# Reordering the kernel tail (which token tile is summed ahead, residual matmuls, warm-up matmuls, row read-back order) and one weight load in the mixer's sync queue

A Trainium2 kernel in raw Bass, reviewed for correctness before it was run.

## The reference

~~~python
import math
import jax, jax.numpy as jnp
from jax import lax
import numpy as np
D_MODEL = 1024
BATCH = 1
SEQ = 512
DEPTH = 1
CHUNK = 64
N_META = 16
D_CONV = D_MODEL // 4
CONV_WIDTH = 31
N_Q_HEADS = 8
N_KV_HEADS = 2
HEAD_DIM = 64
D_ATTN = N_Q_HEADS * HEAD_DIM
D_KV = N_KV_HEADS * HEAD_DIM
WINDOW = 128
N_PREV_CHUNKS = WINDOW // CHUNK - 1
N_HGRN_HEADS = 4
HGRN_DIM = 64
D_HGRN = N_HGRN_HEADS * HGRN_DIM
D_MIX = D_CONV + D_ATTN + D_HGRN
IN_SPLITS = (2 * D_CONV, D_ATTN, D_KV, D_KV, D_HGRN, D_HGRN, D_HGRN, D_HGRN)
D_IN_PROJ = 2 * D_CONV + D_ATTN + 2 * D_KV + 4 * D_HGRN
N_GROUPS = 4
EXPERTS_PER_GROUP = 8
N_EXPERTS = N_GROUPS * EXPERTS_PER_GROUP
TOP_K = 2
D_EXPERT = D_MODEL // 4
EPS = 1e-6
kernel_name = "hymba_chunked_conv_swa_hgrn2_hmoe"
def _rmsnorm(x, g):
    xf = x.astype(jnp.float32)
    y = xf * lax.rsqrt(jnp.mean(xf * xf, axis=-1, keepdims=True) + EPS)
    return (y * g.astype(jnp.float32)).astype(x.dtype)
def _split_cols(u):
    pts = [int(p) for p in np.cumsum(np.array(IN_SPLITS))[:-1]]
    return jnp.split(u, pts, axis=-1)
def _alibi_slopes(n_heads):
    return jnp.exp2(-8.0 * (jnp.arange(n_heads, dtype=jnp.float32) + 1.0) / n_heads)
def _conformer_conv(u, dw_w, dw_b, ln_g, ln_b):
    a, gate = jnp.split(u, 2, axis=-1)
    h = a * jax.nn.sigmoid(gate)
    h = lax.conv_general_dilated(
        h, dw_w[:, None, :].astype(h.dtype), window_strides=(1,),
        padding=[(CONV_WIDTH - 1, 0)],
        dimension_numbers=('NWC', 'WIO', 'NWC'), feature_group_count=D_CONV)
    hf = (h + dw_b).astype(jnp.float32)
    mu = jnp.mean(hf, axis=-1, keepdims=True)
    var = jnp.mean(jnp.square(hf - mu), axis=-1, keepdims=True)
    hf = (hf - mu) * lax.rsqrt(var + EPS) * ln_g.astype(jnp.float32) + ln_b.astype(jnp.float32)
    return jax.nn.silu(hf).astype(u.dtype)
def _sink_attention(q, k, v, bias, valid, sinks):
    s = jnp.einsum('...ikgd,...jkd->...kgij', q, k).astype(jnp.float32) * (HEAD_DIM ** -0.5)
    s = jnp.where(valid, s + bias, -jnp.inf)
    sink = jnp.broadcast_to(sinks.astype(jnp.float32)[:, :, None, None], s.shape[:-1] + (1,))
    p = jax.nn.softmax(jnp.concatenate([s, sink], axis=-1), axis=-1)[..., :-1]
    return jnp.einsum('...kgij,...jkd->...ikgd', p.astype(v.dtype), v)
def _swa_mixer(q, k, v, sinks):
    B, L, _ = q.shape
    G = N_Q_HEADS // N_KV_HEADS
    q = q.reshape(B, L, N_KV_HEADS, G, HEAD_DIM)
    k = k.reshape(B, L, N_KV_HEADS, HEAD_DIM)
    v = v.reshape(B, L, N_KV_HEADS, HEAD_DIM)
    slopes = _alibi_slopes(N_Q_HEADS).reshape(N_KV_HEADS, G)
    sinks = sinks.reshape(N_KV_HEADS, G)
    qm, km, vm = q[:, :N_META], k[:, :N_META], v[:, :N_META]
    pm = jnp.arange(N_META)
    dist_m = jnp.abs(pm[:, None] - pm[None, :]).astype(jnp.float32)
    out_m = _sink_attention(qm, km, vm, -slopes[:, :, None, None] * dist_m, True, sinks)
    nc = (L - N_META) // CHUNK
    qr = q[:, N_META:].reshape(B, nc, CHUNK, N_KV_HEADS, G, HEAD_DIM)
    kr = k[:, N_META:].reshape(B, nc, CHUNK, N_KV_HEADS, HEAD_DIM)
    vr = v[:, N_META:].reshape(B, nc, CHUNK, N_KV_HEADS, HEAD_DIM)
    def shift(a, p):
        return jnp.pad(a, ((0, 0), (p, 0), (0, 0), (0, 0), (0, 0)))[:, :nc]
    prevs = list(range(N_PREV_CHUNKS, 0, -1))
    kb = jnp.concatenate([jnp.broadcast_to(km[:, None], (B, nc, N_META, N_KV_HEADS, HEAD_DIM))]
                         + [shift(kr, p) for p in prevs] + [kr], axis=2)
    vb = jnp.concatenate([jnp.broadcast_to(vm[:, None], (B, nc, N_META, N_KV_HEADS, HEAD_DIM))]
                         + [shift(vr, p) for p in prevs] + [vr], axis=2)
    c = jnp.arange(nc)[:, None]
    j = jnp.arange(CHUNK)[None, :]
    qpos = N_META + c * CHUNK + j
    kpos = jnp.concatenate([jnp.broadcast_to(pm[None], (nc, N_META))]
                           + [N_META + (c - p) * CHUNK + j for p in prevs] + [qpos], axis=1)
    kvalid = jnp.concatenate([jnp.ones((nc, N_META), bool)]
                             + [jnp.broadcast_to(c >= p, (nc, CHUNK)) for p in prevs]
                             + [jnp.ones((nc, CHUNK), bool)], axis=1)
    dist = jnp.abs(qpos[:, :, None] - kpos[:, None, :]).astype(jnp.float32)
    bias = -slopes[None, :, :, None, None] * dist[:, None, None]
    out_r = _sink_attention(qr, kb, vb, bias, kvalid[:, None, None, None, :], sinks)
    return jnp.concatenate([out_m.reshape(B, N_META, D_ATTN),
                            out_r.reshape(B, nc * CHUNK, D_ATTN)], axis=1)
def _hgrn2_chunk_step(S, inp):
    q, k, v, g = inp
    b = jnp.cumsum(g, axis=2)
    causal = jnp.tril(jnp.ones((CHUNK, CHUNK), bool))[:, :, None]
    decay = jnp.exp(jnp.where(causal, b[:, :, :, None, :] - b[:, :, None, :, :], -jnp.inf))
    A = jnp.einsum('bhtd,bhsd,bhtsd->bhts', q, k, decay)
    o = jnp.einsum('bhtd,bhde->bhte', q * jnp.exp(b), S) + jnp.einsum('bhts,bhse->bhte', A, v)
    b_last = b[:, :, -1:, :]
    S_new = jnp.exp(b_last[:, :, 0])[..., None] * S + jnp.einsum('bhsd,bhse->bhde', k * jnp.exp(b_last - b), v)
    return S_new, o
def _hgrn2_mixer(q, f_logit, i_in, g_out, lb, norm_g):
    B, L, _ = q.shape
    H, dk = N_HGRN_HEADS, HGRN_DIM
    f32 = jnp.float32
    qf = jax.nn.silu(q.astype(f32))
    z = f_logit.astype(f32)
    log_f = jnp.logaddexp(jnp.log(lb), jnp.log1p(-lb) + jax.nn.log_sigmoid(z))
    kf = (1.0 - lb) * jax.nn.sigmoid(-z)
    vf = i_in.astype(f32)
    pad = (-L) % CHUNK
    n = (L + pad) // CHUNK
    def to_chunks(a):
        a = jnp.pad(a, ((0, 0), (pad, 0), (0, 0)))
        return a.reshape(B, n, CHUNK, H, dk).transpose(1, 0, 3, 2, 4)
    S0 = jnp.zeros((B, H, dk, dk), f32)
    _, o = lax.scan(_hgrn2_chunk_step, S0, (to_chunks(qf), to_chunks(kf), to_chunks(vf), to_chunks(log_f)))
    o = o.transpose(1, 0, 3, 2, 4).reshape(B, n * CHUNK, H, dk)[:, pad:]
    o = o * lax.rsqrt(jnp.mean(o * o, axis=-1, keepdims=True) + EPS) * norm_g.astype(f32).reshape(H, dk)
    o = o.reshape(B, L, D_HGRN) * jax.nn.silu(g_out.astype(f32))
    return o.astype(q.dtype)
def _hier_moe(h, w_rg, b_rg, w_re, b_re, w_gate, w_up, w_down):
    B, L, D = h.shape
    f32 = jnp.float32
    x = h.reshape(-1, D)
    N = x.shape[0]
    p_group = jax.nn.softmax((x @ w_rg).astype(f32) + b_rg.astype(f32), axis=-1)
    g_w, g_idx = lax.top_k(p_group, 1)
    e_logits = ((x @ w_re).astype(f32) + b_re.astype(f32)).reshape(N, N_GROUPS, EXPERTS_PER_GROUP)
    e_logits = jnp.take_along_axis(
        e_logits, jnp.broadcast_to(g_idx[:, :, None], (N, 1, EXPERTS_PER_GROUP)), axis=1)[:, 0]
    p_exp = jax.nn.softmax(e_logits, axis=-1)
    e_w, e_idx = lax.top_k(p_exp, TOP_K)
    e_w = e_w / jnp.sum(e_w, axis=-1, keepdims=True)
    comb = jnp.sum(jax.nn.one_hot(e_idx, EXPERTS_PER_GROUP, dtype=f32) * e_w[..., None], axis=1) * g_w
    comb = jax.nn.one_hot(g_idx[:, 0], N_GROUPS, dtype=f32)[:, :, None] * comb[:, None, :]
    wg = w_gate.reshape(N_GROUPS, EXPERTS_PER_GROUP, D, D_EXPERT)
    wu = w_up.reshape(N_GROUPS, EXPERTS_PER_GROUP, D, D_EXPERT)
    wd = w_down.reshape(N_GROUPS, EXPERTS_PER_GROUP, D_EXPERT, D)
    y = jnp.zeros((N, D), f32)
    for grp in range(N_GROUPS):
        act = jax.nn.silu(jnp.einsum('nd,edf->nef', x, wg[grp])) * jnp.einsum('nd,edf->nef', x, wu[grp])
        act = act * comb[:, grp, :, None].astype(act.dtype)
        y = y + jnp.einsum('nef,efd->nd', act, wd[grp]).astype(f32)
    return y.reshape(B, L, D).astype(h.dtype)
def setup_inputs(seed: int = 0) -> dict:
    key = jax.random.key(seed)
    ks = jax.random.split(key, 24)
    def n(k, shape, scale):
        return scale * jax.random.normal(k, shape, jnp.float32)
    return {
        "x": n(ks[0], (BATCH, SEQ, D_MODEL), 1.0),
        "meta_tokens": n(ks[1], (N_META, D_MODEL), 1.0),
        "mix_norm": 1.0 + n(ks[2], (DEPTH, D_MODEL), 0.02),
        "w_in": n(ks[3], (DEPTH, D_MODEL, D_IN_PROJ), D_MODEL ** -0.5),
        "conv_dw_w": n(ks[4], (DEPTH, CONV_WIDTH, D_CONV), CONV_WIDTH ** -0.5),
        "conv_dw_b": n(ks[5], (DEPTH, D_CONV), 0.02),
        "conv_ln_g": 1.0 + n(ks[6], (DEPTH, D_CONV), 0.02),
        "conv_ln_b": n(ks[7], (DEPTH, D_CONV), 0.02),
        "attn_sinks": n(ks[8], (DEPTH, N_Q_HEADS), 0.5),
        "hgrn_lb_logits": n(ks[9], (DEPTH, D_HGRN), 0.5),
        "hgrn_norm_g": 1.0 + n(ks[10], (DEPTH, D_HGRN), 0.02),
        "w_out": n(ks[11], (DEPTH, D_MIX, D_MODEL), D_MIX ** -0.5),
        "ffn_norm": 1.0 + n(ks[12], (DEPTH, D_MODEL), 0.02),
        "w_router_group": n(ks[13], (DEPTH, D_MODEL, N_GROUPS), D_MODEL ** -0.5),
        "b_router_group": n(ks[14], (DEPTH, N_GROUPS), 0.01),
        "w_router_expert": n(ks[15], (DEPTH, D_MODEL, N_EXPERTS), D_MODEL ** -0.5),
        "b_router_expert": n(ks[16], (DEPTH, N_EXPERTS), 0.01),
        "w_exp_gate": n(ks[17], (DEPTH, N_EXPERTS, D_MODEL, D_EXPERT), D_MODEL ** -0.5),
        "w_exp_up": n(ks[18], (DEPTH, N_EXPERTS, D_MODEL, D_EXPERT), D_MODEL ** -0.5),
        "w_exp_down": n(ks[19], (DEPTH, N_EXPERTS, D_EXPERT, D_MODEL), D_EXPERT ** -0.5),
        "final_norm": 1.0 + n(ks[20], (D_MODEL,), 0.02),
    }
def reference(x, meta_tokens, mix_norm, w_in, conv_dw_w, conv_dw_b, conv_ln_g, conv_ln_b,
              attn_sinks, hgrn_lb_logits, hgrn_norm_g, w_out, ffn_norm, w_router_group,
              b_router_group, w_router_expert, b_router_expert, w_exp_gate, w_exp_up,
              w_exp_down, final_norm):
    B = x.shape[0]
    h_res = jnp.concatenate([jnp.broadcast_to(meta_tokens[None].astype(x.dtype), (B, N_META, D_MODEL)), x], axis=1)
    lbs = jnp.cumsum(jax.nn.softmax(hgrn_lb_logits.astype(jnp.float32), axis=0), axis=0)
    lbs = lbs - lbs[0]
    for l in range(DEPTH):
        h = _rmsnorm(h_res, mix_norm[l])
        u = h @ w_in[l]
        u_conv, q_a, k_a, v_a, q_h, f_h, i_h, g_h = _split_cols(u)
        y_conv = _conformer_conv(u_conv, conv_dw_w[l], conv_dw_b[l], conv_ln_g[l], conv_ln_b[l])
        y_attn = _swa_mixer(q_a, k_a, v_a, attn_sinks[l])
        y_hgrn = _hgrn2_mixer(q_h, f_h, i_h, g_h, lbs[l], hgrn_norm_g[l])
        h_res = h_res + jnp.concatenate([y_conv, y_attn, y_hgrn], axis=-1) @ w_out[l]
        h_res = h_res + _hier_moe(_rmsnorm(h_res, ffn_norm[l]), w_router_group[l], b_router_group[l],
                                  w_router_expert[l], b_router_expert[l], w_exp_gate[l],
                                  w_exp_up[l], w_exp_down[l])
    return _rmsnorm(h_res, final_norm)[:, N_META:]
_drawn_inputs = setup_inputs
def setup_inputs(seed=0):
    import zlib
    import numpy as np
    out = dict(_drawn_inputs(seed))
    spreads = {}
    factors = {'conv_ln_g': 9.369,
     'conv_ln_b': 3.949,
     'attn_sinks': 15.319,
     'hgrn_norm_g': 11.845,
     'b_router_group': 11.442,
     'b_router_expert': 12.745,
     'final_norm': 8.67,
     'ffn_norm': 2.673}
    for name, (base, spread) in spreads.items():
        noise = np.random.default_rng([zlib.crc32(name.encode()), seed]).standard_normal(out[name].shape)
        drawn = base * np.exp(spread * noise) if base else spread * noise
        out[name] = __import__('jax').numpy.asarray(drawn.astype(out[name].dtype))
    for name, factor in factors.items():
        out[name] = (out[name] * factor).astype(out[name].dtype)
    return out
~~~

## The kernel before

This version passed the check below.

Parts that the change does not touch are left out, as marked.

~~~python
import numpy as np
import concourse.bass as bass
from concourse import mybir
from collections import namedtuple
from contextlib import ExitStack
F32 = mybir.dt.float32
I32 = mybir.dt.int32
U32 = mybir.dt.uint32
ALU = mybir.AluOpType
ACT = mybir.ActivationFunctionType
AX = mybir.AxisListType.X
P = 128
D = 1024
KT = D // P
SEQ = 512
NT = SEQ // P
META = 16
CHUNK = 64
NC_ = SEQ // CHUNK
TAPS = 31
HD = 64
NQ, NKV = 8, 2
NE, NG, EPG = 32, 4, 8
DE = 256
EPS = 1e-6
LEVELS = (32, 16, 8, 4, 2, 1)
BC = 64
XS = 2
RING = 7
SLOTS = 4
HELD = RING - SLOTS
HEAVY, MID = 4, 10
AT_MID = RING + HEAVY
AT_LIGHT = AT_MID + MID - HELD
LIGHT = NE - AT_LIGHT
MID_COL = HEAVY
LIGHT_COL = MID_COL + MID // 2
MID_LESS = 2 * (AT_MID - HELD) - 4 * MID_COL - AT_LIGHT + 4 * LIGHT_COL
HEAVY_LESS = 2 * RING + 2 * MID_COL - AT_MID + HELD
assert MID_LESS == AT_LIGHT
ET = NT - 1
EARLY = SLOTS // 2
AT_REST = LIGHT_COL + -(-LIGHT // 4)
AT_REST += AT_REST % 2
REST = (range(0, SLOTS),)
COLUMNS = AT_REST + len(REST)
MORE = NE
NCOL = COLUMNS + MORE
ROWS_A, ROWS_B = 64, 32
# ... lines 50 to 62 left out
PLAN = rows_plan()
AT_ONCE = 3
ORDER = [(0, 0), (0, 1), (1, 0), (1, 1), (2, 0), (1, 2), (1, 3), (2, 1)]
ORDER += [(i, n) for i in range(AT_ONCE, len(PLAN)) for n in range(len(PLAN[i][2]))]
assert sorted(ORDER) == [(i, n) for i, c in enumerate(PLAN) for n in range(len(c[2]))]
USE = []
# ... lines 69 to 73 left out
BLOCKS = []
# ... lines 75 to 77 left out
LAST_OF = [max(n for n, k in enumerate(BLOCKS) if k.s == s) for s in range(NE)]
END_OF = [max(n for n, k in enumerate(BLOCKS) if k.i == i) for i in range(len(PLAN))]
AHEAD = 4
TURNED_IN = {1: 1, 3: 2}
TURNED_IN.update({END_OF[i - 1]: i for i in range(AT_ONCE, len(PLAN))})
assert all(b < min(n for n, k in enumerate(BLOCKS) if k.i == i) and (i < 2 or b > END_OF[i - 2]) for b, i in TURNED_IN.items())
KIND = [k for k, _, _ in PLAN]
LAST = len(PLAN) - 1
LAST_ROWS = max(row + size for _, row, size in PLAN[LAST][2])
OWN = len(BLOCKS) - len(PLAN[LAST][2])
MIX_AT = 18
GAIN_AT = 32
GAIN_AFTER = min(i for i, n in enumerate(END_OF) if n >= MIX_AT + NT)
GATHERED = [i for i, k in enumerate(KIND) if k != "picked"]
PICKED = KIND.index("picked")
# ... lines 93 to 96 left out
FROM_END = slice(1, 3)
assert PLAN[PICKED][1] % 2 == 0
FAR = 8192
NEG = -1.0e30
C_A, C_GATE, C_Q, C_K, C_V = 0, 256, 512, 1024, 1152
C_HQ, C_HF, C_HI, C_HG = 1280, 1536, 1792, 2048
D_IN = 2304
K_ID = 0
K_ONE = K_ID + P
K_EPS = K_ONE + P
K_FIRST = K_EPS + 1
K_TRI = K_FIRST
K_MEAN = K_TRI + P
K_HEAD = K_MEAN + P
K_RESET = K_HEAD + P
K_MASK = K_RESET + SEQ
K_DIST = K_MASK + (len(LEVELS) + 1) * CHUNK
DW = CHUNK + META + P
K_IOTA = K_DIST + NT * DW
K_TOK = K_IOTA + P
K_KEY = K_TOK + NT
K_KEYC = K_KEY + NE
K_ALL = K_KEYC + 1
K_DEAD = K_MASK
FAST = ("a", "hq", "hf", "hg", "q0", "q1")
P1, P6, P5, P2, P7, P3, P4 = range(7)
U2, S15, C22, C12, C21 = range(5)
FAST_COL = {"a": C_A, "hq": C_HQ, "hf": C_HF, "hg": C_HG, "q0": C_Q, "q1": C_Q + 2 * P}
FAST_BANKS = {"a": (4, 5, 6), "hq": (0, 1, 2), "hf": (4, 5, 6), "hg": (0, 1, 2), "q0": (4, 3, 2), "q1": (4, 5, 6)}
EDGE = META + 2 * P
KH = KT // 2
# ... lines 128 to 161 left out
def trunk(nc, x, w_in, attn_sinks, w_out, ffn_norm, w_router_group, b_router_group, w_router_expert,
          b_router_expert, final_norm, w_exp, turned, params, table, normed, expert_out, resid, out):
    ctx = ExitStack()
    with ctx:
        def sb(name, shape, dt=F32, of=ctx):
            return of.enter_context(nc.sbuf_tensor(name, shape, dt))
        def sem(name):
            return ctx.enter_context(nc.semaphore(name))
        bank_pair = [ctx.enter_context(nc.psum_tensor(f"bank_pair{i}", [P, 1024], F32)) for i in range(4)]
# ... lines 171 to 196 left out
        TT = META + SEQ
# ... lines 198 to 200 left out
        KW = META + P
        PIECE = KT * DE
# ... lines 203 to 208 left out
        PARTS = 3 * KH * P
# ... lines 210 to 247 left out
        A = hgrn_cols[2].rearrange("p (c t) -> p c t", c=2)
# ... lines 249 to 262 left out
        SCORES_AT = 8
        MEANS_AT = 1
        SQUARES_AT = 4
        NORM_AT = 8
        LAST_PART_AT = 10
        ADD_AT = (5, 11)
        TURN_BANK = {(0, 0): 0, (0, 1): 1, (1, 0): 2, (1, 1): 3, (2, 0): 5, (2, 1): 6, (3, 0): 3, (3, 1): 5}
# ... lines 270 to 301 left out
        JUNK = NT * 2 * D
# ... lines 303 to 311 left out
        NR = NG + NE
# ... lines 313 to 385 left out
        PROD = ["gate0", "gate1", "k", "v0", "v1", "v2", "v3", "vm"]
        COL = {"gate0": C_GATE, "gate1": C_GATE + P, "k": C_K}
        LOADS = [(C_A, 256), (C_K, 256), (C_HQ, 256), (C_HF, 256), (C_HG, 256), (C_Q, 512), (C_HI, 256)]
        LOAD_OF = {"a": 0, "k": 1, "hq": 2, "hf": 3, "hg": 4, "q": 5, "v": 6}
        GATE_KS = (slice(0, 2), slice(2, 4), slice(4, 8))
        EVAC = ["k", "gate0", "gate1", *PROD[3:]]
# ... lines 392 to 395 left out
        HALF = TT // 2
        BANKS = {"gate0": (0, 1), "gate1": (2, 3), "k": (6, 7), "v0": (0,), "v1": (1,), "v2": (2,), "v3": (3,), "vm": (4,)}
# ... lines 398 to 433 left out
        def load_gate_up(sp, of, slot, d):
            sp.dma_start(gate_up_of_slot[slot], of(w_exp)[:, PIECE:]).then_inc(d, 16)
        def load_down(sp, of, slot, d):
            sp.dma_start(down_of_slot[slot], of(w_exp)[:, 0:PIECE]).then_inc(d, 16)
        def mixer_sync(sp):
# ... lines 439 to 451 left out
            for i, (c0, n) in enumerate(LOADS):
                sp.dma_start(w_in_sb[:, :, c0:c0 + n], w_v[:, :, c0:c0 + n]).then_inc(d_win[i], 16)
                if i == len(LOADS) - 1:
                    sp.dma_start(cst[:, K_FIRST:], table[:, K_FIRST:]).then_inc(d_rest, 16)
            wo_v = w_out[0].rearrange("(k p) n -> p k n", p=P)
# ... lines 457 to 462 left out
            sp.dma_start(kept[:, :].rearrange("p (j d) -> p j d", j=ET), x[0, 0:ET * P, :].rearrange("(j p) d -> p j d", p=P)).then_inc(d_resid, 16)
            sp.dma_start(xr[ET], x[0, ET * P:, :]).then_inc(d_resid, 16)
            w_out_in(1)
            def of(s_):
# ... lines 467 to 469 left out
            load_gate_up(sp, of(2), 2, d_gu[2])
            load_down(sp, of(2), 2, d_dn[2])
            load_gate_up(sp, of(3), 3, d_gu[3])
            load_down(sp, of(3), 3, d_dn[3])
            load_down(sp, of(1), 1, d_dn[1])
            load_down(sp, of(4), 4, d_dn[4])
            sp.wait_ge(d_gu[2], 16)
            for k in range(2):
                sp.dma_start(expert_out[k * SEQ:(k + 1) * SEQ, :].rearrange("(p j) d -> p (j d)", p=P),
                             slot_of[2][:, PIECE:3 * PIECE]).then_inc(d_fill, 16)
            sp.wait_ge(y_a, 2 * NT)
            load_gate_up(sp, of(1), 1, d_gu[1])
            sp.wait_ge(wr_ready, 1)
            load_gate_up(sp, of(4), 4, d_gu[4])
            sp.wait_ge(oproj, 2 * NT - 1)
            load_down(sp, of(5), 5, d_dn[5])
            load_gate(sp, of(5), 5, d_gu[5])
            sp.wait_ge(h2_done, 2 * NT)
            sp.dma_start(resid[ET * P:, :], xr[ET]).then_inc(d_spill, 16)
            sp.wait_ge(oproj, 2 * NT)
            load_down(sp, of(0), 0, d_dn[0])
            load_up(sp, of(5), 5, d_gu[5])
            sp.wait_ge(d_norm, 16 * ET)
            load_down(sp, of(RING - 1), RING - 1, d_dn[RING - 1])
            sp.wait_ge(d_spill, 16)
            sp.wait_ge(xf_ready, NT)
            load_gate_up(sp, of(6), 6, d_gu[6])
        def mixer_scalar(act):
            an = [0]
            def step(ins):
                an[0] += 1
                ins.then_inc(a_step, 1)
                act.wait_ge(a_step, an[0])
            act.dma_start(cols[:, :], params).then_inc(d_par, 16)
            act.dma_start(cst[:, 0:K_FIRST], table[:, 0:K_FIRST]).then_inc(d_cst, 16)
            act.preload_act_table_set("natural_log_exp_and_others")
# ... lines 506 to 626 left out
            act.wait_ge(conv_means, 2)
            act.wait_ge(lev_w, len(LEVELS))
            step(nc.scalar.activation(ed[0][:, 0, :], bank[7][:, :], ACT.Ln, bias=eps))
            nc.scalar.activation(ed[0][:, 0, :], ed[0][:, 0, :], ACT.Exp, scale=-0.5).then_inc(conv_factor, 1)
# ... lines 631 to 685 left out
            U = 2 * NT
# ... lines 687 to 720 left out
        def mixer_vector(dve):
# ... lines 722 to 730 left out
            V = nc.vector
# ... lines 732 to 1114 left out
            U = 2 * NT
# ... lines 1116 to 1233 left out
            def places():
# ... lines 1235 to 1263 left out
                dve.wait_ge(picked_rows, 2)
                dve.wait_ge(d_norm, 16 * NT)
                for k in range(2):
                    for j in range(0, NT, 2):
# ... lines 1268 to 1307 left out
        def mixer_tensor(pe):
            T = nc.tensor
# ... lines 1310 to 1428 left out
            def conv_sums():
                pe.wait_ge(conv_done, 3)
                pe.wait_ge(d_rest, 16)
                T.matmul(bank[7][:, :], mean, osq[:, 0, :], start=True, stop=True).then_inc(conv_means, 1)
            def conv_squares():
                pe.wait_ge(conv_factor, 2)
                T.matmul(bank[7][:, :], mean, osq[:, 0, :], start=True, stop=True).then_inc(conv_means, 1)
            def scores(u):
                p, g, i = u // 2, u % 2, u % 2
# ... lines 1438 to 1494 left out
            def hgrn_means(ti):
                pe.wait_ge(osq_done, ti + 1)
                pe.wait_ge(o_taken, ti + 1)
                T.matmul(bank[7][:, :], cst[:, K_HEAD:K_HEAD + P], qf[:, ti, :], start=True, stop=True).then_inc(ms_done, 1)
            def turn(u):
                pe.wait_ge(p_ready, u + 1)
# ... lines 1501 to 1544 left out
            def router_turn(j, n):
                pe.wait_ge(h2_done, 2 * j + n + 1)
                for k in range(4):
                    ins = T.transpose(bank[TURN_BANK[j, n]][:, k * P:(k + 1) * P], xr[j][:, (4 * n + k) * P:(4 * n + k + 1) * P], ident)
                ins.then_inc(xfT, 1)
            def router(j, out_b, ks):
# ... lines 1551 to 1562 left out
            U = 2 * NT
# ... lines 1564 to 1587 left out
            def early_ranks():
                pe.wait_ge(picks, ET)
                o = bank[1]
                T.matmul(o[:, 0:3 * NE], tri, both[:, 0:3, :], start=True, stop=False)
                T.matmul(o[:, NE:3 * NE], ones, both[:, 0:2, :], start=False, stop=False)
                T.matmul(o[:, 2 * NE:3 * NE], ones, both[:, 0, :], start=False, stop=True).then_inc(ranks, 1)
            def early_lists():
                pe.wait_ge(match, 1)
                vals = early_val.rearrange("p k j n -> p (k j) n")
                for i in range(2 * ET):
                    for n in range(2):
                        T.matmul(bank[2][n * ROWS_A:(n + 1) * ROWS_A, 0:EARLY], early_slot[:, i, :], vals[:, i, n::2],
                                 start=(i == 0), stop=(i == 2 * ET - 1))
                T.matmul(bank[2][:, EARLY:EARLY + SLOTS], ones, sum3[:, 0:SLOTS], start=True, stop=True).then_inc(slots, 1)
            tri, ones = cst[:, K_TRI:K_TRI + P], cst[:, K_ONE:K_ONE + P]
            router_of(0)
# ... lines 1604 to 1620 left out
        def mixer_gpsimd(pool):
            Q = nc.gpsimd
            Q.dma_start(sink[:, :], attn_sinks.to_broadcast([P, NQ])).then_inc(d_sink, 16)
            pool.wait_ge(product, 1)
            Q.dma_start(rbias[:, 0:NG], b_router_group[0:1, :].to_broadcast([P, NG])).then_inc(d_rt, 16)
            Q.dma_start(rbias[:, NG:], b_router_expert[0:1, :].to_broadcast([P, NE])).then_inc(d_rt, 16)
            pool.wait_ge(g_used, 2 * (len(LEVELS) + 1))
            Q.dma_start(wr[:, :, 0:NG], w_router_group[0].rearrange("(k p) n -> p k n", p=P)).then_inc(d_rt, 16)
            Q.dma_start(wr[:, :, NG:], w_router_expert[0].rearrange("(k p) n -> p k n", p=P)).then_inc(d_rt, 16)
            pool.wait_ge(part_made, part_count("q1", P4))
            Q.dma_start(gain, ffn_norm[0:1, :].to_broadcast([P, D])).then_inc(d_gain, 16)
            for j in range(ET):
                pool.wait_ge(xf_ready, j + 1)
                Q.dma_start(normed[j * P:(j + 1) * P, :], xf[:, j, :]).then_inc(d_norm, 16)
        NB = len(BLOCKS)
        MIX_BANK = ((2, 3), (1, 6), (7, 0), (4, 5))
        WHOLE = 2
        total = bank_pair[2][:, :]
        weight_of = area_x[:, 0:2 * P].rearrange("p (k n) -> p k n", k=2)
        ROOM_FROM = max(LAST_OF[RING - 1::RING]) + 1
        SUMS = 2 * ET
        def turn_x(T, src):
            cols_of = src.rearrange("p (d k) -> p k d", k=KT)
            for k in range(KT):
                ins = T.transpose(bank[2 + k // 4][:, (k % 4) * P:(k % 4 + 1) * P], cols_of[:, k, :], ident)
            return ins
        def gate_up(T, out_b, x, slot, ks):
            for k in ks:
                for h in range(2):
# ... lines 1650 to 1659 left out
        def turn_act(T):
            return T.transpose(bank[4][:, 0:P], ab, ident)
        def turn_act_small(T):
            return T.transpose(bank[4][:, 0:BC], ab[BC:P, :], ident[BC:P, BC:P])
        def down(T, out_b, slot):
            for f in range(2):
# ... lines 1666 to 1679 left out
            return bank[2 + h][:, :].rearrange("p (k c) -> p k c", k=4)
        def rows_of(i):
            return len(PLAN[i][2]) * ROWS_B if KIND[i] == "picked" else P
        def y_part(buf, row, n):
            return buf[row:row + BC, n * 512:(n + 1) * 512]
        def y_quarter(buf, row, n):
            return buf[row:row + 32, n * 256:(n + 1) * 256]
        def sent(i):
            return 16 * (i // 2 + 1)
        def sent_in_all(u):
            return 16 * len(range(u, LAST, 2))
        def rows_back(queue, with_resid):
            for j in range(NT):
                if with_resid and j == ET:
                    queue.dma_start(xr[j], resid[j * P:(j + 1) * P, :]).then_inc(d_spill, 16)
                for k in range(2):
                    queue.dma_start(ye[k][:, j, :], expert_out[k * SEQ + j * P:k * SEQ + (j + 1) * P, :]).then_inc(d_x[j], 16)
        def experts_sync(sp):
            sp.wait_ge(d_fill, 32)
            sp.wait_ge(tables, 1)
            for s_ in range(RING, NE):
                slot = s_ % RING
                e = sp.value_load(tab[0:1, 1 + MORE + USE[s_]:2 + MORE + USE[s_]], min_val=0, max_val=NE - 1)
                of = lambda w: w[bass.ds(e, 1)].rearrange("a p n -> (a p) n")
                sp.wait_ge(gu_done, LAST_OF[s_ - RING] + 1)
                load_gate_up(sp, of, slot, d_gu[slot])
                sp.wait_ge(dn_done, LAST_OF[s_ - RING] + 1)
                load_down(sp, of, slot, d_dn[slot])
            sp.wait_ge(gu_done, max(LAST_OF[RING - 1::RING]) + 1)
            sp.wait_ge(tables, 2)
            more = sp.value_load(tab[0:1, 0:1], min_val=0, max_val=MORE)
            for u in range(2):
                sp.wait_ge(d_sc[u], sent_in_all(u))
            rows_back(sp, True)
            with sp.If(more > 0):
                sp.wait_ge(o_ready, NT + 1)
                with sp.Fori(0, more) as m:
# ... lines 1717 to 1720 left out
                    load_gate_up(sp, of, 0, m_w)
                    load_down(sp, of, 0, m_w)
                sp.wait_ge(m_free, more + 1)
                sp.sem_inc(passed, 1)
# ... lines 1725 to 1731 left out
        def experts_scalar(act, weights):
            A_ = nc.scalar
            def x_half(i):
                act.wait_ge(xT_made, i + 1)
                A_.activation(xT_half(i, 0), bank_half(0)[:, :, 0:rows_of(i)], ACT.Copy).then_inc(xT_lo, 1)
            def x_halves(i):
                x_half(i)
                A_.activation(xT_half(i, 1), bank_half(1)[:, :, 0:rows_of(i)], ACT.Copy).then_inc(xT_hi, 1)
            def act_turned(b_):
                act.wait_ge(aT_made, b_ + 1)
                n = 2 * BLOCKS[b_].size
                A_.activation(aT[:, 0:n], bank[4][:, 0:n], ACT.Copy).then_inc(aT_ready, 1)
            def y_both(b_):
# ... lines 1745 to 1748 left out
                if k.size == BC:
                    A_.activation(y_part(yb[k.i % 2], k.row, 0), src[0:BC, :], ACT.Copy).then_inc(y_lo, 1)
                    A_.activation(y_part(yb[k.i % 2], k.row, 1), src[BC:P, :], ACT.Copy).then_inc(y_hi, 1)
                else:
                    for q in range(4):
                        ins = A_.activation(y_quarter(yb[k.i % 2], k.row, q), src[q * 32:(q + 1) * 32, 0:256], ACT.Copy)
                        if q % 2 == 1:
                            ins.then_inc(y_lo if q == 1 else y_hi, 1)
# ... lines 1757 to 1769 left out
            def y_out(b_):
# ... lines 1771 to 1775 left out
                if k.size == BC:
                    A_.activation(y_part(yb[k.i % 2], k.row, 0), src[0:BC, :], ACT.Copy).then_inc(y_lo, 1)
                else:
                    A_.activation(y_quarter(yb[k.i % 2], k.row, 0), src[0:32, 0:256], ACT.Copy)
                    A_.activation(y_quarter(yb[k.i % 2], k.row, 1), src[32:64, 0:256], ACT.Copy).then_inc(y_lo, 1)
            x_halves(0)
            weights()
# ... lines 1783 to 1810 left out
            for j in range(ET):
                act.wait_ge(summed, j + 1)
                row_stats(j, 0, xr[j])
            act.wait_ge(mixed, 2 * ET + 1)
            row_stats(ET, 0, total)
            with act.If(more > 0):
                with act.Fori(0, more) as m:
# ... lines 1818 to 1821 left out
                    act.wait_ge(m_down, m + 1)
                    A_.activation(y_part(yb[0], 0, 0), bank[5][0:BC, :], ACT.Copy).then_inc(m_ylo, 1)
                act.wait_ge(first_sum, SUMS + 2 * NT)
                for j in range(NT):
                    row_stats(j, 2 * NT, xr[j])
                act.wait_ge(o_ready, 2 * (NT + 1))
            act.wait_ge(o_ready, NT + 1)
            act.dma_start(out[0, ET * P:, D // 2:], ye[0][:, ET, D // 2:]).then_inc(d_out, 16)
        def experts_vector(dve, sort_in, order, experts, words, places, index, spare_in, spares, last_rows, last_rows_turned, gain_taken):
            V = nc.vector
            def x_half(i):
                dve.wait_ge(xT_made, i + 1)
                V.tensor_copy(xT_half(i, 1), bank_half(1)[:, :, 0:rows_of(i)]).then_inc(xT_hi, 1)
            def act_turned(b_):
                dve.wait_ge(aT_made, b_ + 1)
# ... lines 1837 to 1846 left out
            def y_out(b_):
# ... lines 1848 to 1852 left out
                if k.size == BC:
                    V.tensor_copy(y_part(yb[k.i % 2], k.row, 1), src[BC:P, :]).then_inc(y_hi, 1)
                else:
                    V.tensor_copy(y_quarter(yb[k.i % 2], k.row, 2), src[64:96, 0:256])
                    V.tensor_copy(y_quarter(yb[k.i % 2], k.row, 3), src[96:128, 0:256]).then_inc(y_hi, 1)
            def row_weights():
                dve.wait_ge(gu_done, ROOM_FROM)
                for k in range(2):
                    V.tensor_scalar(weight_of[:, k, :], ident, w_rest[:, k, ET:ET + 1], None, ALU.mult).then_inc(diag_ready, 1)
            sort_in()
            gated(0)
# ... lines 1864 to 1886 left out
            more = dve.value_load(tab[0:1, 0:1], min_val=0, max_val=MORE)
            for b_ in range(OWN, NB):
                act_turned(b_ - 1)
                y_out(b_ - 1)
                gated(b_)
                if b_ == NB - 2:
                    row_weights()
            def rows_ahead(j):
                dve.wait_ge(d_x[j], 16 + 32)
                for k in range(2):
                    V.scalar_tensor_tensor(out=xr[j], in0=ye[k][:, j, :], scalar=w_rest[:, k, j:j + 1], in1=xr[j],
                                           op0=ALU.mult, op1=ALU.add).then_inc(first_sum, 1)
                    dve.wait_ge(first_sum, 2 * j + k + 1)
            def last_added(j):
                dve.wait_ge(mixed, 2 * j + 2)
                for n in range(2):
                    h = slice(n * 512, (n + 1) * 512)
                    ins = V.tensor_tensor(xr[j][:, h], bank[MIX_BANK[j][n]][:, :], xr[j][:, h], ALU.add)
                ins.then_inc(summed, 1)
            def token_sums(j):
                dve.wait_ge(d_x[j], 16 + 32)
                for n in range(2):
                    dve.wait_ge(mixed, 2 * j + n + 1)
                    h = slice(n * 512, (n + 1) * 512)
                    V.scalar_tensor_tensor(out=xr[j][:, h], in0=ye[0][:, j, h], scalar=w_rest[:, 0, j:j + 1],
                                           in1=bank[MIX_BANK[j][n]][:, :], op0=ALU.mult, op1=ALU.add).then_inc(first_sum, 1)
                dve.wait_ge(first_sum, 2 * j + 2)
                V.scalar_tensor_tensor(out=xr[j], in0=ye[1][:, j, :], scalar=w_rest[:, 1, j:j + 1], in1=xr[j],
                                       op0=ALU.mult, op1=ALU.add).then_inc(summed, 1)
            def spare_rows(j):
                dve.wait_ge(d_x[j], 16 + 32 + 32)
                for k in range(2):
                    V.scalar_tensor_tensor(out=xr[j], in0=ye[k][:, j, :], scalar=w_spare[:, k, j:j + 1], in1=xr[j],
                                           op0=ALU.mult, op1=ALU.add).then_inc(first_sum, 1)
                    dve.wait_ge(first_sum, SUMS + 2 * j + k + 1)
            def row_norm(j, s, src):
                if j == s == 0:
                    dve.wait_ge(mix_ready, 3)
                dve.wait_ge(ostat, s + j + 1)
                for c in [slice(0, D)] if j < NT - 1 else [slice(0, D // 2), slice(D // 2, D)]:
                    V.scalar_tensor_tensor(out=ye[0][:, j, c], in0=src[:, c], scalar=rstd[:, j:j + 1], in1=gain_out[:, c],
                                           op0=ALU.mult, op1=ALU.mult).then_inc(o_ready, 1)
            for j in range(WHOLE):
                rows_ahead(j)
            for j in range(WHOLE):
                last_added(j)
            row_norm(0, 0, xr[0])
            for j in range(WHOLE, ET):
                token_sums(j)
                row_norm(j - 1, 0, xr[j - 1])
            row_norm(ET - 1, 0, xr[ET - 1])
            row_norm(ET, 0, total)
            with dve.If(more > 0):
                V.tensor_copy(xr[ET], total).then_inc(summed, 1)
                with dve.Fori(0, more) as m:
                    dve.wait_ge(m_xT, m + 1)
                    V.tensor_copy(xT_half(0, 1), bank_half(1)).then_inc(m_xTr, 1)
                    dve.wait_ge(m_sg, m + 1)
                    V.tensor_tensor(ab, sg, bank[0][:, P:2 * P], ALU.mult).then_inc(m_act, 1)
                    dve.wait_ge(m_aT, m + 1)
                    V.tensor_copy(aT, bank[4][:, 0:P]).then_inc(m_aTr, 1)
                    dve.wait_ge(m_down, m + 1)
                    V.tensor_copy(y_part(yb[0], 0, 1), bank[5][BC:P, :]).then_inc(m_yhi, 1)
                dve.wait_ge(summed, NT)
                for j in range(NT):
                    spare_rows(j)
                for j in range(NT):
                    row_norm(j, NT, xr[j])
        def experts_tensor(pe):
            T = nc.tensor
            tri, ones = cst[:, K_TRI:K_TRI + P], cst[:, K_ONE:K_ONE + P]
            def counts_of():
                pe.wait_ge(picks, NT)
                T.matmul(bank[7][0:NE, 2 * NE:2 * NE + 1], sum3, one, start=True, stop=False)
                T.matmul(bank[7][0:NE, 2 * NE:2 * NE + 1], both[:, ET, :], one, start=False, stop=True)
                T.matmul(bank[7][:, 0:2 * NE], ones, t32[:, 0:2, :], start=True, stop=False)
                T.matmul(bank[7][:, 0:NE], ones, both[:, ET, :], start=False, stop=False)
                T.matmul(bank[7][:, NE:2 * NE], tri, both[:, ET, :], start=False, stop=True).then_inc(counts, 1)
            def positions():
                pe.wait_ge(order_in, 1)
                T.matmul(bank[7][:, 0:NE], cst[0:NE, K_ONE:K_ONE + P], above[0:NE, :], start=True, stop=True)
                T.matmul(bank[7][0:NE, NCOL:NCOL + 1], above[0:NE, :], one[0:NE, :], start=True, stop=True).then_inc(ordered, 1)
            def expert_list():
                pe.wait_ge(order_in, 2)
                T.matmul(bank[7][0:1, 0:NE], cst[0:NE, K_TOK:K_TOK + 1], here[0:NE, :], start=True, stop=True).then_inc(ordered, 1)
            def slot_lists():
                for k in range(2):
# ... lines 1974 to 1978 left out
            def spare_list():
                pe.wait_ge(order_in, 3)
                T.matmul(bank[7][0:1, NE:2 * NE], one[0:NE, :], upto[0:NE, :], start=True, stop=True).then_inc(ordered, 1)
            def pick_rows():
                pe.wait_ge(xT_lo, PICKED)
                pe.wait_ge(xT_hi, PICKED)
                pe.wait_ge(xf_ready, NT)
                pe.wait_ge(rest_in, 1)
                for h in range(2):
                    T.matmul(bank[2 + h][0:rows_of(PICKED), :], rest_is, xf[:, ET, h * 512:(h + 1) * 512],
                             start=True, stop=True).then_inc(picked_rows, 1)
            def x_turn(i):
                pe.wait_ge(xT_lo, i)
                pe.wait_ge(xT_hi, i)
                if KIND[i] == "picked":
                    pe.wait_ge(rows_picked, 2)
                    turn_x(T, x_picked).then_inc(xT_made, 1)
                else:
                    pe.wait_ge(d_xg[buffer_of(i)], 16 * gathers_to(i))
                    turn_x(T, xg[buffer_of(i)]).then_inc(xT_made, 1)
            def last_rows_turned():
                pe.wait_ge(mix_made, NT)
                for j in range(NT):
                    ins = T.transpose(bank[7][:, j * P:(j + 1) * P], mix[:, j, :], ident)
                ins.then_inc(mix_turned, 1)
            def gain_spread(h):
                pe.wait_ge(d_gain, 32)
                pe.wait_ge(mix_ready, 1 + h)
                T.matmul(bank[7][:, :], cst[0:1, K_ONE:K_ONE + P], gain_out[0:1, h * 512:(h + 1) * 512],
                         start=True, stop=True).then_inc(mix_turned, 1)
            def resid_in(j):
                for n in range(2):
                    T.matmul(bank[MIX_BANK[j][n]][:, :], ident, xr[j][:, n * 512:(n + 1) * 512], start=True, stop=False)
            def keep_warm(n, width):
                for _ in range(n):
                    T.matmul(bank[2][:, 0:width], ident, cst[:, 0:width], start=True, stop=True)
            def last_rows():
                pe.wait_ge(y_lo, NB)
                pe.wait_ge(y_hi, NB)
                for j in range(NT):
                    for n in range(2):
                        ins = T.matmul(bank[MIX_BANK[j][n]][:, :], mix_flat[0:LAST_ROWS, j * P:(j + 1) * P],
                                       yb[LAST % 2][0:LAST_ROWS, n * 512:(n + 1) * 512], start=j != WHOLE, stop=j < ET)
                        if j < ET:
                            ins.then_inc(mixed, 1)
                pe.wait_ge(d_spill, 32)
                for n in range(2):
                    T.matmul(bank[MIX_BANK[ET][n]][:, :], ident, xr[ET][:, n * 512:(n + 1) * 512], start=False, stop=False)
                pe.wait_ge(diag_ready, 2)
                pe.wait_ge(d_x[ET], 16 + 32)
                for k in range(2):
                    for n in range(2):
                        ins = T.matmul(bank[MIX_BANK[ET][n]][:, :], weight_of[:, k, :], ye[k][:, ET, n * 512:(n + 1) * 512],
                                       start=False, stop=k == 1)
                ins.then_inc(mixed, 1)
            def x_of(k):
                return xT[k.i % 2][:, :, k.row:k.row + k.size]
            def gate_up_of(b_, ks):
                k = BLOCKS[b_]
                f = gate_up if k.size == BC else gate_up_small
                return f(T, bank[b_ % 2], x_of(k), k.s % RING, ks)
            def act_turn(b_):
                pe.wait_ge(act_ready, b_ + 1)
# ... lines 2042 to 2044 left out
            def out_of(b_):
                k = BLOCKS[b_]
                pe.wait_ge(aT_ready, b_ + 1)
                pe.wait_ge(d_dn[k.s % RING], 16 * (k.s // RING + 1))
                if b_ >= 2:
                    pe.wait_ge(y_lo, b_ - 1)
                    pe.wait_ge(y_hi, b_ - 1)
                f = down if k.size == BC else down_small
                f(T, bank[5 + b_ % 2], k.s % RING).then_inc(dn_done, 1)
            def gate_up_loads(s_):
                return 16 * (s_ // RING + (2 if s_ % RING == 5 else 1))
            def gate_up_first(b_):
                k = BLOCKS[b_]
                if k.opens:
                    pe.wait_ge(xT_lo, k.i + 1)
                    pe.wait_ge(xT_hi, k.i + 1)
                if b_ >= 2:
                    pe.wait_ge(act_ready, b_ - 1)
                pe.wait_ge(d_gu[k.s % RING], gate_up_loads(k.s))
                gate_up_of(b_, range(KT // 2))
            def gate_up_second(b_):
# ... lines 2066 to 2084 left out
                    counts_of()
                if b_ == 1:
                    expert_list()
                if b_ >= 1:
                    out_of(b_ - 1)
                if b_ == 2:
                    slot_lists()
                if b_ == MIX_AT + NT:
                    last_rows_turned()
                if GAIN_AT <= b_ < GAIN_AT + 2:
                    gain_spread(b_ - GAIN_AT)
            for b_ in range(OWN, NB):
                act_turn(b_ - 1)
                out_of(b_ - 1)
                if b_ == NB - 1:
                    pe.wait_ge(mix_ready, 3)
                    for j in range(WHOLE, ET):
                        resid_in(j)
                gate_up_first(b_)
                gate_up_second(b_)
            keep_warm(2, 64)
            act_turn(NB - 1)
            keep_warm(1, 64)
            out_of(NB - 1)
            keep_warm(1, 64)
            keep_warm(1, 2 * P)
            last_rows()
            pe.wait_ge(tables, 2)
            more = pe.value_load(tab[0:1, 0:1], min_val=0, max_val=MORE)
            with pe.If(more > 0):
# ... lines 2115 to 2127 left out
        def experts_gpsimd(pool):
            Q = nc.gpsimd
            def index_of(i, early, late_):
                kind, c, _ = PLAN[i]
                return bass.IndirectOffsetOnAxis(ap=(early if kind == "early" else late_)[:, c:c + 1].bitcast(U32), axis=0)
            def rows_in(i):
# ... lines 2134 to 2139 left out
            def rows_out(i):
                pool.wait_ge(y_lo, END_OF[i] + 1)
                pool.wait_ge(y_hi, END_OF[i] + 1)
                Q.indirect_dma_start(expert_out, index_of(i, idx_es, idx_s),
                                     yb[i % 2], None, bounds_check=2 * SEQ - 1, oob_is_err=False).then_inc(d_sc[i % 2], 16)
            def column(dst, idx, m, steps):
                Q.tensor_copy(dst, idx[0:BC, bass.ds(m + COLUMNS, 1)]).then_inc(m_col, 1)
                pool.wait_ge(m_col, steps)
                pool.sem_inc(passed, 1)
            pool.wait_ge(d_norm, 16 * ET)
            pool.wait_ge(routed, 1)
            early_in, late_in = ([i for i in GATHERED if KIND[i] == k] for k in ("early", "late"))
            rows_in(early_in[0])
            pool.wait_ge(xf_ready, NT)
            Q.dma_start(normed[ET * P:, :], xf[:, ET, :]).then_inc(d_norm, 16)
            pool.wait_ge(fstat, NT)
            rows_in(early_in[1])
            pool.wait_ge(d_fill, 32)
            rows_out(0)
            pool.wait_ge(d_norm, 16 * NT)
            pool.wait_ge(routed, 2)
            rows_in(late_in[0])
            rows_in(late_in[1])
            rows_out(1)
            for i in range(2, LAST):
                if i + 3 < len(PLAN):
                    rows_in(i + 3)
                rows_out(i)
# ... lines 2168 to 2170 left out
            for s_ in range(XS):
                pool.wait_ge(d_xg[s_], 16 * len([c for c in GATHERED if buffer_of(c) == s_]))
            for u in range(2):
                pool.wait_ge(d_sc[u], sent_in_all(u))
# ... lines 2175 to 2177 left out
            with pool.If(more > 0):
                with pool.Fori(0, more) as m:
# ... lines 2180 to 2189 left out
                    Q.indirect_dma_start(expert_out, bass.IndirectOffsetOnAxis(ap=col_s.bitcast(U32), axis=0),
                                         yb[0][0:BC, :], None, bounds_check=2 * SEQ - 1, oob_is_err=False).then_inc(m_sc, 16)
                    pool.wait_ge(m_sc, m * 16 + 16)
                    pool.sem_inc(m_free, 1)
# ... lines 2194 to 2212 left out
_INS = ["x", "w_in", "attn_sinks", "w_out", "ffn_norm", "w_router_group", "b_router_group", "w_router_expert",
# ... lines 2214 to 2223 left out
def kernel(**inputs):
# ... lines 2225 to 2230 left out
    for name in _INS:
        a = _np.ascontiguousarray(inputs[name])
        arrays[f"in_{name}"] = a
        args.append(nc.dram_tensor(f"in_{name}", a.shape, _mybir.dt.from_np(a.dtype), kind="ExternalInput").ap())
    arrays["in_w_exp"] = expert_rows(*(_np.asarray(inputs[f"w_exp_{n}"]) for n in ("gate", "up", "down")))
    args.append(nc.dram_tensor("in_w_exp", arrays["in_w_exp"].shape, F32, kind="ExternalInput").ap())
    arrays["in_turned"] = token_columns(*(_np.asarray(inputs[n]) for n in ("meta_tokens", "x")))
    args.append(nc.dram_tensor("in_turned", arrays["in_turned"].shape, F32, kind="ExternalInput").ap())
    arrays["in_params"] = param_columns(*(_np.asarray(inputs[n]) for n in (
        "conv_dw_w", "mix_norm", "conv_dw_b", "conv_ln_g", "conv_ln_b", "hgrn_norm_g", "ffn_norm")))
    args.append(nc.dram_tensor("in_params", arrays["in_params"].shape, F32, kind="ExternalInput").ap())
    arrays["in_table"] = shape_constants()
    args.append(nc.dram_tensor("in_table", arrays["in_table"].shape, F32, kind="ExternalInput").ap())
    normed = nc.dram_tensor("normed", (SEQ, D), F32, kind="Internal").ap()
    expert_out = nc.dram_tensor("expert_out", (2 * SEQ, D), F32, kind="Internal").ap()
    out = nc.dram_tensor("out_0", (1, SEQ, D), F32, kind="ExternalOutput").ap()
    resid = nc.dram_tensor("resid", (SEQ, D), F32, kind="Internal").ap()
# ... lines 2248 to 2251 left out
~~~

## The change

The change shortens the end of the kernel. Only tile 1 is now summed on the Vector engine ahead of the last expert rows. Tile 0 gets its residual through the tensor engine, in two halves slipped into the last two blocks, and is finished like tile 2. The read-back order, summing order and semaphore thresholds follow the new order, the clock-warming matmuls move off the bank that now holds tile 0, and the down weights of ring slot 6 are requested earlier.

~~~diff
--- before.py
+++ after.py
@@ -483,15 +483,15 @@
             load_gate_up(sp, of(4), 4, d_gu[4])
             sp.wait_ge(oproj, 2 * NT - 1)
             load_down(sp, of(5), 5, d_dn[5])
             load_gate(sp, of(5), 5, d_gu[5])
+            sp.wait_ge(d_norm, 16 * ET)
+            load_down(sp, of(RING - 1), RING - 1, d_dn[RING - 1])
             sp.wait_ge(h2_done, 2 * NT)
             sp.dma_start(resid[ET * P:, :], xr[ET]).then_inc(d_spill, 16)
             sp.wait_ge(oproj, 2 * NT)
             load_down(sp, of(0), 0, d_dn[0])
             load_up(sp, of(5), 5, d_gu[5])
-            sp.wait_ge(d_norm, 16 * ET)
-            load_down(sp, of(RING - 1), RING - 1, d_dn[RING - 1])
             sp.wait_ge(d_spill, 16)
             sp.wait_ge(xf_ready, NT)
             load_gate_up(sp, of(6), 6, d_gu[6])
         def mixer_scalar(act):
@@ -1633,9 +1633,10 @@
                 pool.wait_ge(xf_ready, j + 1)
                 Q.dma_start(normed[j * P:(j + 1) * P, :], xf[:, j, :]).then_inc(d_norm, 16)
         NB = len(BLOCKS)
         MIX_BANK = ((2, 3), (1, 6), (7, 0), (4, 5))
-        WHOLE = 2
+        AHEAD_TILE = 1
+        BACK = (AHEAD_TILE, 0, 2, 3)
         total = bank_pair[2][:, :]
         weight_of = area_x[:, 0:2 * P].rearrange("p (k n) -> p k n", k=2)
         ROOM_FROM = max(LAST_OF[RING - 1::RING]) + 1
         SUMS = 2 * ET
@@ -1688,9 +1689,9 @@
             return 16 * (i // 2 + 1)
         def sent_in_all(u):
             return 16 * len(range(u, LAST, 2))
         def rows_back(queue, with_resid):
-            for j in range(NT):
+            for j in BACK:
                 if with_resid and j == ET:
                     queue.dma_start(xr[j], resid[j * P:(j + 1) * P, :]).then_inc(d_spill, 16)
                 for k in range(2):
                     queue.dma_start(ye[k][:, j, :], expert_out[k * SEQ + j * P:k * SEQ + (j + 1) * P, :]).then_inc(d_x[j], 16)
@@ -1895,9 +1896,9 @@
                 dve.wait_ge(d_x[j], 16 + 32)
                 for k in range(2):
                     V.scalar_tensor_tensor(out=xr[j], in0=ye[k][:, j, :], scalar=w_rest[:, k, j:j + 1], in1=xr[j],
                                            op0=ALU.mult, op1=ALU.add).then_inc(first_sum, 1)
-                    dve.wait_ge(first_sum, 2 * j + k + 1)
+                    dve.wait_ge(first_sum, k + 1)
             def last_added(j):
                 dve.wait_ge(mixed, 2 * j + 2)
                 for n in range(2):
                     h = slice(n * 512, (n + 1) * 512)
@@ -1909,9 +1910,9 @@
                     dve.wait_ge(mixed, 2 * j + n + 1)
                     h = slice(n * 512, (n + 1) * 512)
                     V.scalar_tensor_tensor(out=xr[j][:, h], in0=ye[0][:, j, h], scalar=w_rest[:, 0, j:j + 1],
                                            in1=bank[MIX_BANK[j][n]][:, :], op0=ALU.mult, op1=ALU.add).then_inc(first_sum, 1)
-                dve.wait_ge(first_sum, 2 * j + 2)
+                dve.wait_ge(first_sum, 4 if j == 0 else 2 * ET)
                 V.scalar_tensor_tensor(out=xr[j], in0=ye[1][:, j, :], scalar=w_rest[:, 1, j:j + 1], in1=xr[j],
                                        op0=ALU.mult, op1=ALU.add).then_inc(summed, 1)
             def spare_rows(j):
                 dve.wait_ge(d_x[j], 16 + 32 + 32)
@@ -1925,17 +1926,14 @@
                 dve.wait_ge(ostat, s + j + 1)
                 for c in [slice(0, D)] if j < NT - 1 else [slice(0, D // 2), slice(D // 2, D)]:
                     V.scalar_tensor_tensor(out=ye[0][:, j, c], in0=src[:, c], scalar=rstd[:, j:j + 1], in1=gain_out[:, c],
                                            op0=ALU.mult, op1=ALU.mult).then_inc(o_ready, 1)
-            for j in range(WHOLE):
-                rows_ahead(j)
-            for j in range(WHOLE):
-                last_added(j)
-            row_norm(0, 0, xr[0])
-            for j in range(WHOLE, ET):
-                token_sums(j)
-                row_norm(j - 1, 0, xr[j - 1])
-            row_norm(ET - 1, 0, xr[ET - 1])
+            rows_ahead(AHEAD_TILE)
+            token_sums(0)
+            last_added(AHEAD_TILE)
+            token_sums(2)
+            for j in range(ET):
+                row_norm(j, 0, xr[j])
             row_norm(ET, 0, total)
             with dve.If(more > 0):
                 V.tensor_copy(xr[ET], total).then_inc(summed, 1)
                 with dve.Fori(0, more) as m:
@@ -2005,21 +2003,21 @@
                 pe.wait_ge(d_gain, 32)
                 pe.wait_ge(mix_ready, 1 + h)
                 T.matmul(bank[7][:, :], cst[0:1, K_ONE:K_ONE + P], gain_out[0:1, h * 512:(h + 1) * 512],
                          start=True, stop=True).then_inc(mix_turned, 1)
-            def resid_in(j):
-                for n in range(2):
+            def resid_in(j, halves=range(2)):
+                for n in halves:
                     T.matmul(bank[MIX_BANK[j][n]][:, :], ident, xr[j][:, n * 512:(n + 1) * 512], start=True, stop=False)
             def keep_warm(n, width):
                 for _ in range(n):
-                    T.matmul(bank[2][:, 0:width], ident, cst[:, 0:width], start=True, stop=True)
+                    T.matmul(bank[4][:, 512 - width:512], ident, cst[:, 0:width], start=True, stop=True)
             def last_rows():
                 pe.wait_ge(y_lo, NB)
                 pe.wait_ge(y_hi, NB)
                 for j in range(NT):
                     for n in range(2):
                         ins = T.matmul(bank[MIX_BANK[j][n]][:, :], mix_flat[0:LAST_ROWS, j * P:(j + 1) * P],
-                                       yb[LAST % 2][0:LAST_ROWS, n * 512:(n + 1) * 512], start=j != WHOLE, stop=j < ET)
+                                       yb[LAST % 2][0:LAST_ROWS, n * 512:(n + 1) * 512], start=j in (AHEAD_TILE, ET), stop=j < ET)
                         if j < ET:
                             ins.then_inc(mixed, 1)
                 pe.wait_ge(d_spill, 32)
                 for n in range(2):
@@ -2093,14 +2091,17 @@
                     last_rows_turned()
                 if GAIN_AT <= b_ < GAIN_AT + 2:
                     gain_spread(b_ - GAIN_AT)
             for b_ in range(OWN, NB):
+                if b_ >= NB - 2:
+                    pe.wait_ge(xT_lo, len(PLAN))
+                    pe.wait_ge(xT_hi, len(PLAN))
+                    resid_in(0, [b_ - NB + 2])
                 act_turn(b_ - 1)
                 out_of(b_ - 1)
                 if b_ == NB - 1:
                     pe.wait_ge(mix_ready, 3)
-                    for j in range(WHOLE, ET):
-                        resid_in(j)
+                    resid_in(2)
                 gate_up_first(b_)
                 gate_up_second(b_)
             keep_warm(2, 64)
             act_turn(NB - 1)
~~~

## The check

The check is the build for the chip, then a run in the instruction-level simulator with its race detector on. The run must end, and the outputs must be finite and agree with the reference within bounds. The ways it can end:

A. it passes
B. a data race: two accesses to the same memory (SBUF, PSUM or DRAM) that nothing orders, a PSUM bank conflict among them
C. a semaphore race: a wait that different increments can meet, or an increment or clear that is not ordered with a wait and can change what the wait sees
D. deadlock or hang: instructions wait on each other for ever, whether the build finds the cycle, the simulator stops, or the run times out
E. NaN or inf turns up in an output or on the way
F. wrong values: finite, but they differ from the reference by more than the check allows
G. a read of memory that was never written or still holds another tile's data, or an access out of bounds
H. the build refuses the kernel: no space, an operand or instruction that the hardware rules do not allow, or a check of the builder such as low-precision accumulation
I. the chip stops the program with an error

## The review, before the run

**Block counts.** `row_weights()` runs at `b_ == NB - 2` inside `range(OWN, NB)`. `gain_spread` at blocks 32 and 33 must run before OWN. The column arithmetic gives 8 + 10 + 14 + 4 = 36 blocks, so NB is 36, OWN is 34. `resid_in(0, [b_ - NB + 2])` therefore runs once for bank 2 and once for bank 3.

**Banks 2 and 3.** Their last readers are the x copies. The new waits `xT_lo, len(PLAN)` and `xT_hi, len(PLAN)` cover them. At block 34 they come before `act_turn(33)`, so they would hang only if the last x copy sat behind block 33's turned activations. `TURNED_IN` places that turn in block 33, and the Vector engine's final loop holds no x copy. The Scalar loop is hidden, so a small doubt remains.

**Accumulation flags.** Tiles 0 and 2 are opened by `resid_in` and continued with start False. Tiles 1 and 3 start in `last_rows`. Nothing else starts a group in banks 2, 3, 7 or 0 in between. Bank 0 is free because block 35 uses bank 1, and `mix_ready` 3 covers bank 7.

**Semaphores.**
- `first_sum`: tile 1 gives 1 and 2, tile 0 gives 3 and 4 (wait 4), tile 2 gives 5 and 6 (wait 6). SUMS is 6, so the spare path still lines up.
- `mixed`: tile 0 waits 1 and 2, tile 1 waits 4, tile 2 waits 5 and 6, and Scalar waits 7. All match the PE order.
- `summed`: 1, 2, 3 still mean tiles 0, 1, 2, as Scalar's loop expects.
- `d_x[j]` is per tile, so the BACK order is harmless.

**xr.** Vector overwrites xr[0] only after `mixed` 1 and 2, which follow PE's residual reads. xr[1] is no PE operand in the tail, and its two additions are closed by `first_sum` 2. `row_norm` still waits on `ostat`.

**Sync queue.** `load_down` of slot 6 keeps its `d_norm` 48 wait but loses `h2_done` 8 and `oproj` 8. If the slot lies over xf tiles 0 to 2, the writes of xf already follow every older use and the DMA wait covers the reads. The layout is hidden, so a little race risk stays. `d_norm` 48 does not appear to need any later load from this queue, so no cycle is visible.

**Bank 4, the place that deserves the least trust.** `keep_warm` now writes `bank[4][:, 512 - width:512]`. Bank 4 is also where `turn_act_small` puts the turned activations, which another engine copies out with `bank[4][:, 0:n]`, n = 64. Each call in turn:
- `keep_warm(2, 64)` before `act_turn(NB - 1)` is safe. `out_of(34)` has waited `aT_ready` 35, so the previous copy is finished.
- `keep_warm(1, 64)` directly after `act_turn(NB - 1)` has no wait. The transpose raises `aT_made` 36 and Scalar may start reading columns 0 to 63. Meanwhile PE writes columns 448 to 511 of the same bank on all partitions. PE's next wait on that reader is `aT_ready` 36 in `out_of(NB - 1)`, which comes after the matmul.
- The calls after `out_of(NB - 1)` are ordered by that wait.

The column offset keeps the bytes apart, but not the bank. The Trainium skill's PSUM page says a TensorE write and a ScalarE or VectorE access collide on one bank and quadrant even at disjoint columns, and asks for a semaphore per bank and quadrant. The old version wrote bank 2, which had no reader then. Elsewhere in the visible code, in `y_out`, two engines share a bank only by partition halves (`src[0:BC, :]` against `src[BC:P, :]`). If the detector compares only bytes, this passes.

**Numerics and build.** Tile 0 takes the path tile 2 already took through the identity matmul. Shapes and operand kinds are unchanged.

Chances: A 0.37, B 0.51, C 0.02, D 0.04, E 0.01, F 0.02, G 0.01, H 0.01, I 0.01.

Forecast: B

## The result

The version failed with a data race.

~~~text
PsumBankConflict: PSUM bank conflict (core 0): Activation READ(bank_pair2) and the earlier PE WRITE(bank_pair2) both use PSUM bank 4, partitions 0-31, and nothing orders them: the earlier instruction is PE instruction #2267 and engine Activation is only synchronized with PE instructions through #2266. Two engines may not access one 2048-byte PSUM bank within the same 32-partition quadrant at the same time, reads included and whether or not their bytes overlap (here partitions 0-127 on PE and 0-127 on Activation): the bank is one single-ported RAM per partition and the hardware does not arbitrate. On trn2 the NEFF runs to completion and NRT reports TRAINIUM_NC_ERROR_TYPE_PSUM_COLLISION (NRT_EXEC_COMPLETED_WITH_ERR, code 1004), a colliding read can return corrupted data and a colliding Activation or DVE write is mostly dropped; measured for every pairing of a PE write, an Activation read or write and a DVE read or write in one block, clean across quadrants and across banks. Order the two with a semaphore wait, or put them on different banks. (neuron-cc's scheduler fences such pairs, in a pass concourse does not run; Tile serializes the accesses to each PSUM bank.)
Prior Instruction I-5698 :  PE Matmult out=[dt.float32@bank_pair2_set+448:[[1024, 128], [1, 64]]] in=[dt.float32@cst_set:[[2598, 128], [1, 64]], dt.float32@cst_set:[[2598, 128], [1, 128]]] start_tensor_calc=True stop_tensor_calc=True tile_size=(128, 128) tile_position=(0, 0) 
Current Instruction I-1290 : ACT Activation wait:S[aT_made]>=40 out=[dt.float32@cst_set+641:[[2598, 128], [1, 64]]] in=[dt.float32@bank_pair2_set:[[1024, 128], [1, 64]], 0, 1, 0] func=ActivationFunctionType.Copy  update:S[aT_ready]++1
~~~

## The repair

A later version passed the same check. Against the failing version:

~~~diff
--- before.py
+++ after.py
@@ -2003,19 +2003,19 @@
                 pe.wait_ge(d_gain, 32)
                 pe.wait_ge(mix_ready, 1 + h)
                 T.matmul(bank[7][:, :], cst[0:1, K_ONE:K_ONE + P], gain_out[0:1, h * 512:(h + 1) * 512],
                          start=True, stop=True).then_inc(mix_turned, 1)
             def resid_in(j, halves=range(2)):
                 for n in halves:
                     T.matmul(bank[MIX_BANK[j][n]][:, :], ident, xr[j][:, n * 512:(n + 1) * 512], start=True, stop=False)
             def keep_warm(n, width):
                 for _ in range(n):
-                    T.matmul(bank[4][:, 512 - width:512], ident, cst[:, 0:width], start=True, stop=True)
+                    T.matmul(bank[2][:, 0:width], ident, cst[:, 0:width], start=True, stop=True)
             def last_rows():
                 pe.wait_ge(y_lo, NB)
                 pe.wait_ge(y_hi, NB)
                 for j in range(NT):
                     for n in range(2):
                         ins = T.matmul(bank[MIX_BANK[j][n]][:, :], mix_flat[0:LAST_ROWS, j * P:(j + 1) * P],
                                        yb[LAST % 2][0:LAST_ROWS, n * 512:(n + 1) * 512], start=j in (AHEAD_TILE, ET), stop=j < ET)
                         if j < ET:
                             ins.then_inc(mixed, 1)
@@ -2086,35 +2086,34 @@
                 if b_ >= 1:
                     out_of(b_ - 1)
                 if b_ == 2:
                     slot_lists()
                 if b_ == MIX_AT + NT:
                     last_rows_turned()
                 if GAIN_AT <= b_ < GAIN_AT + 2:
                     gain_spread(b_ - GAIN_AT)
             for b_ in range(OWN, NB):
-                if b_ >= NB - 2:
+                if b_ == NB - 2:
                     pe.wait_ge(xT_lo, len(PLAN))
                     pe.wait_ge(xT_hi, len(PLAN))
-                    resid_in(0, [b_ - NB + 2])
+                    resid_in(0, [1])
                 act_turn(b_ - 1)
                 out_of(b_ - 1)
                 if b_ == NB - 1:
                     pe.wait_ge(mix_ready, 3)
                     resid_in(2)
                 gate_up_first(b_)
                 gate_up_second(b_)
             keep_warm(2, 64)
             act_turn(NB - 1)
             keep_warm(1, 64)
             out_of(NB - 1)
-            keep_warm(1, 64)
-            keep_warm(1, 2 * P)
+            resid_in(0, [0])
             last_rows()
             pe.wait_ge(tables, 2)
             more = pe.value_load(tab[0:1, 0:1], min_val=0, max_val=MORE)
             with pe.If(more > 0):
                 pe.wait_ge(summed, NT)
                 with pe.Fori(0, more) as m:
                     pe.wait_ge(m_xg, m * 16 + 16)
                     pe.sem_inc(passed, 1)
                     turn_x(T, xg[0]).then_inc(m_xT, 1)
~~~

## Which parts matter

Each of these was run through the same check:

- only the part of the repair at lines 2095 to 2098 (from `if b_ >= NB - 2:`) of the failing version: failed with a data race, as before
- only the part of the repair at lines 2110 to 2111 (from `keep_warm(1, 64)`) of the failing version: failed with a data race, as before
- the repair without its part at lines 2012 to 2012 (from `T.matmul(bank[4][:, 512 - width:512], ident, cst[:, 0:width], start=Tr`) of the failing version: failed with a data race, as before

## Why

**The fault.** The change moved the warm-up matmuls from bank 2 to the end of bank 4:

`T.matmul(bank[4][:, 512 - width:512], ident, cst[:, 0:width], start=True, stop=True)`

Bank 4 is also where the turned activations land. `turn_act_small` writes `bank[4][:, 0:BC]`, and another engine copies that out with `A_.activation(aT[:, 0:n], bank[4][:, 0:n], ACT.Copy)`.

At the end of the tensor program the order is `act_turn(NB - 1)`, `keep_warm(1, 64)`, `out_of(NB - 1)`. The transpose in `act_turn` raises `aT_made`, and that is all the copy waits for. PE goes straight on to the warm-up matmul. Its next wait for the copy is `pe.wait_ge(aT_ready, b_ + 1)` inside `out_of`, one matmul too late.

**How the message follows.** The copy waits for `S[aT_made]>=40`. Since `act_turned(b_)` waits for `b_ + 1`, this is block 39. In the visible code the only `keep_warm` directly behind an `act_turn` follows `act_turn(NB - 1)`, so NB is 40. Activation is synchronized through PE #2266, which fits the transpose that signals the copy. #2267 is the warm-up matmul, with output offset 448 = 512 - 64 and 64 columns. The copy reads columns 0 to 63. The bytes are disjoint, but bank and partitions are the same and nothing orders the two.

The two warm-ups before `act_turn(NB - 1)` are ordered, because `out_of(NB - 2)` has already waited for the previous copy. Those after `out_of(NB - 1)` are ordered by its `aT_ready` wait.

**The repair.** Line 2012 puts the warm-ups back on bank 2. Without it, the other two parts together still fail with a data race, so within this repair this line is needed to remove the conflict. It is a cure: at that point bank 2 has no reader on another engine, since PE has already waited for `xT_lo` and `xT_hi` to reach `len(PLAN)`.

The other two parts make bank 2 free for this. In the failing version `resid_in(0, [b_ - NB + 2])` loads tile 0's first half into bank 2 at block NB - 2, before the warm-ups. The repair loads only the second half (bank 3) there, and loads bank 2 with `resid_in(0, [0])` after `out_of(NB - 1)`, in place of the last two warm-ups. Each of these parts alone fails with a data race, because each leaves the bank 4 warm-up behind `act_turn(NB - 1)`.

Line 2012 alone was not run. By the code it should end the conflict but give wrong values on a chip. A warm-up with `start=True` on bank 2 would overwrite columns 0 to 255 of the residual and clear the bank's written bits. `last_rows`, with `start=False` for tile 0, would then add to warm-up products in those columns and overwrite the rest.

**Unrelated lines.** The earlier `load_down` for slot `RING - 1`, `BACK`, the `first_sum` thresholds, the Vector engine's new order and `start=j in (AHEAD_TILE, ET)` all stay in the version that passed.

**Not settled.** Removing only the `keep_warm(1, 64)` between `act_turn` and `out_of`, or putting an `aT_ready` wait before it, should also order the accesses; not run. The message shown names one conflict, and the full texts of the partial runs are not shown.

## On a chip

Yes, harm is to be expected if the two overlap in time. The Trainium skill's page "PSUM — Partial Sum Buffer" reports that a TensorE write against a ScalarE read in one bank and quadrant raises a collision error, disjoint columns included, and that the reader mostly gets wrong data; here that reader supplies the last block's activations. No chip run of this kernel is shown, so how often the two would meet is open.

## The review in hindsight

The review was right, and the deciding step was to go through the `keep_warm` calls one at a time and ask which wait separates each from the copy out of bank 4. It found that the call "directly after `act_turn(NB - 1)` has no wait", and it did not let the column offset close the matter: "The column offset keeps the bytes apart, but not the bank."

There is one real flaw. It stated "NB is 36, OWN is 34" as settled, and hence `aT_made` 36 and `aT_ready` 36, while the tool shows the copy waiting for 40. The plan that fixes the count is left out of the text, so the number should have been marked as inferred. The finding did not depend on it, since the order around `NB - 1` is the same for any count.

The remark "If the detector compares only bytes, this passes" seems to account for much of the weight left on A. The check's own list names a PSUM bank conflict under B, and with the bank rule in the skill page that gave ground for less of it.

## What to carry to other kernels

When a filler or warm-up matmul is moved to another PSUM bank, list every engine that reads or writes that bank between the neighbouring instructions, and find the wait that orders each pair. Unused columns are not a safe place: the unit of conflict is bank and 32-partition quadrant, not bytes. When the bank a filler used is given live data, check before moving the filler back whether any filler there would run after that data is loaded, because a matmul with `start=True` overwrites its own columns and clears the written bits of the whole bank in the quadrants it writes.
